# A change to a kernel

A Trainium2 kernel in raw Bass. Each change is traced through the code before it is run; then its result is given, and at the end why.

## The inputs

From the reference program:

~~~python
D_MODEL = 1024
BATCH = 1
SEQ = 128
DEPTH = 1
DEC_BATCH = 1
DEC_SEQ = 1024
PAST_LEN = 128
GRID_W = 64
POOL_GROUPS = 4
POOL_GROUP_DIM = D_MODEL // 8
POOL_DIM = POOL_GROUPS * POOL_GROUP_DIM
POOL_WINDOWS = (2, 4, 8, 16)
DN_HEADS = 8
DN_HEAD_DIM = D_MODEL // DN_HEADS
DN_DIM = DN_HEADS * DN_HEAD_DIM
CONV_K = 5
CHUNK = 64
N_BRANCH = 2
N_EXPERTS = 16
EXPERT_DIM = D_MODEL
EC_FACTOR = 2
EPS = 1e-6
OFF_POOL = 0
OFF_Q = OFF_POOL + POOL_DIM
OFF_K = OFF_Q + DN_DIM
OFF_V = OFF_K + DN_DIM
OFF_G = OFF_V + DN_DIM
OFF_BETA = OFF_G + DN_DIM
OFF_ALPHA = OFF_BETA + 2 * DN_HEADS
OFF_MERGE = OFF_ALPHA + 2 * DN_HEADS
IN_COLS = OFF_MERGE + N_BRANCH * D_MODEL
kernel_name = "hybrid_pool_deltanet_ec_diffusion_step"
_drawn_inputs = setup_inputs
def setup_inputs(seed: int = 0) -> dict:
    key = jax.random.key(seed)
    ks = jax.random.split(key, 26)
    f32 = jnp.float32
    def nrm(k, shape, scale):
        return jax.random.normal(k, shape, f32) * scale
    st_shape = (DEC_BATCH, DEPTH, DN_HEADS, DN_HEAD_DIM, DN_HEAD_DIM)
    a_log = jnp.log(jax.random.uniform(ks[10], (DEPTH, 2, DN_HEADS), f32, 1.0, 16.0))
    dt = jax.random.uniform(ks[11], (DEPTH, 2, DN_HEADS), f32, 1e-3, 1e-1)
    dt_bias = dt + jnp.log(-jnp.expm1(-dt))
    return {
        "x_prompt": nrm(ks[0], (BATCH, SEQ, D_MODEL), 1.0),
        "x_sample": nrm(ks[1], (DEC_BATCH, DEC_SEQ, D_MODEL), 1.0),
        "state_dn_fwd": nrm(ks[2], st_shape, 0.5),
        "state_dn_bwd": nrm(ks[3], st_shape, 0.5),
        "c": nrm(ks[4], (DEC_BATCH, D_MODEL), 1.0),
        "c_ctx": nrm(ks[5], (D_MODEL,), 1.0),
        "ada_w": nrm(ks[6], (DEPTH, D_MODEL, 6 * D_MODEL), 0.02),
        "ada_b": nrm(ks[7], (DEPTH, 6 * D_MODEL), 0.02),
        "norm1_g": 1.0 + nrm(ks[8], (DEPTH, D_MODEL), 0.05),
        "norm2_g": 1.0 + nrm(ks[9], (DEPTH, D_MODEL), 0.05),
        "w_in": nrm(ks[12], (DEPTH, D_MODEL, IN_COLS), D_MODEL ** -0.5),
        "pool_w": nrm(ks[13], (DEPTH, POOL_GROUPS, POOL_GROUP_DIM, POOL_GROUP_DIM), POOL_GROUP_DIM ** -0.5),
        "pool_scale": 1.0 + nrm(ks[14], (DEPTH, POOL_DIM), 0.1),
        "pool_proj": nrm(ks[15], (DEPTH, POOL_DIM, D_MODEL), POOL_DIM ** -0.5),
        "dn_conv": nrm(ks[16], (DEPTH, CONV_K, 3 * DN_DIM), CONV_K ** -0.5),
        "dn_a_log": a_log,
        "dn_dt_bias": dt_bias,
        "dn_onorm_g": 1.0 + nrm(ks[17], (DEPTH, DN_HEAD_DIM), 0.05),
        "dn_proj": nrm(ks[18], (DEPTH, DN_DIM, D_MODEL), DN_DIM ** -0.5),
        "w_out": nrm(ks[19], (DEPTH, D_MODEL, D_MODEL), D_MODEL ** -0.5),
        "router_w": nrm(ks[20], (DEPTH, D_MODEL, N_EXPERTS), D_MODEL ** -0.5),
        "exp_w_gate": nrm(ks[21], (DEPTH, N_EXPERTS, D_MODEL, EXPERT_DIM), D_MODEL ** -0.5),
        "exp_w_up": nrm(ks[22], (DEPTH, N_EXPERTS, D_MODEL, EXPERT_DIM), D_MODEL ** -0.5),
        "exp_w_down": nrm(ks[23], (DEPTH, N_EXPERTS, EXPERT_DIM, D_MODEL), EXPERT_DIM ** -0.5),
        "final_norm_g": 1.0 + nrm(ks[24], (D_MODEL,), 0.05),
    }
def setup_inputs(seed=0):
    import zlib
    import numpy as np
    out = dict(_drawn_inputs(seed))
    spreads = {}
    factors = {'state_dn_fwd': 6.441,
     'state_dn_bwd': 5.19,
     'norm2_g': 3.198,
     'pool_scale': 2.74,
     'dn_onorm_g': 7.294}
    for name, (base, spread) in spreads.items():
        noise = np.random.default_rng([zlib.crc32(name.encode()), seed]).standard_normal(out[name].shape)
        drawn = base * np.exp(spread * noise) if base else spread * noise
        out[name] = jnp.asarray(drawn.astype(out[name].dtype))
    for name, factor in factors.items():
        out[name] = (out[name] * factor).astype(out[name].dtype)
    return out
~~~

## The kernel

This version passes the check below. Parts that the changes do not touch are left out, as marked.

~~~python
from contextlib import ExitStack
import numpy as np
import concourse.bass as bass
from concourse import mybir
ALU = mybir.AluOpType
ACT = mybir.ActivationFunctionType
F32 = mybir.dt.float32
F16 = mybir.dt.float16
U32 = mybir.dt.uint32
AX_X = mybir.AxisListType.X
P = 128
D = 1024
KD = D // P
CTX, LAT = 128, 1024
T = CTX + LAT
NT = T // P
# ... lines 17 to 20 left out
GRID_H = LAT // GRID_W
TAPS = 5
PAD = TAPS // 2
E = 16
CAP_L, CAP_C = 2 * LAT // E, 2 * CTX // E
CAP = CAP_L + CAP_C
NQ = 4
QD = D // NQ
QROWS = NQ * CAP_C
# ... lines 30 to 32 left out
OFF_K = OFF_Q + D
OFF_V = OFF_K + D
OFF_G = OFF_V + D
OFF_BETA = OFF_G + D
OFF_ALPHA = OFF_BETA + 2 * H
OFF_MERGE = OFF_ALPHA + 2 * H
IN_COLS = OFF_MERGE + 2 * D
LEVELS = (2, 4, 8, 16, 32, 64)
SIDE = 2 * KD + NG
SIDE_LOOP = 2 * (H - 1)
PW = CTX + LAT + 4 * PAD
CW = PW - 2 * PAD
LAT0 = CTX + 2 * PAD
LN_EXP = "natural_log_exp_and_others"
ROW_ADA_B, ROW_NORM1, ROW_PSCALE, ROW_ONORM, ROW_CCTX, ROW_C, ROW_NORM2 = 0, 48, 56, 60, 61, 69, 77
# ... lines 48 to 54 stand in the diff
}
def tcol(t):
    return 0 if t == 0 else LAT0 + (t - 1) * P
def build(nc, a, out_p, out_s, out_sf, out_sb, dbg=None, stop=99):
    ctx = ExitStack()
    with ctx:
        sems = {}
        def sem(name):
            if name not in sems:
                sems[name] = ctx.enter_context(nc.semaphore(name))
            return sems[name]
        def reach(step):
            return sem(next(f"{e}_once" for e, steps in ONCE.items() if step in steps)), 1
        def at_step(step):
            e = next(e for e, steps in ONCE.items() if step in steps)
            return sem(f"{e}_once"), ONCE[e].index(step) + 1
        dve_steps = [0]
        WORDS = (nc.sbuf_usable_end - nc.sbuf_base) // 4 - 64
        arena = ctx.enter_context(nc.sbuf_tensor("arena", [P, WORDS], F32))
        banks = [ctx.enter_context(nc.psum_tensor(f"bank{i}", [P, 512], F32)) for i in range(8)]
        at_word = [0]
        def take(n):
            o = at_word[0]
            at_word[0] += n
            assert at_word[0] <= WORDS, (at_word[0], WORDS)
            return arena[:, o:o + n]
        NCG = 4
        CG = P // NCG
        mod_dram = nc.dram_tensor("mod_dram", (2, 6 * D), F32).ap()
        b_dram = nc.dram_tensor("b_dram", (H * P, T), F32).ap()
        g_dram = nc.dram_tensor("g_dram", (2 * H, T), F32).ap()
        xn_dram = nc.dram_tensor("xn_dram", (T, D), F32).ap()
        x2_dram = nc.dram_tensor("x2_dram", (T, D), F32).ap()
        side_dram = nc.dram_tensor("side_dram", (SIDE * P, T), F32).ap()
        ident, ones, tri_f, tri_b = (take(P) for _ in range(4))
# ... lines 90 to 105 left out
        PERSIST = at_word[0]
        hT = take(KD * T)
        hT3 = hT.rearrange("p (k t) -> p k t", k=KD)
        BT_AT = at_word[0]
        HEADS_AT = at_word[0] + KD * T
        block = ctx.enter_context(nc.Block())
        at_word[0] = BT_AT
# ... lines 113 to 117 left out
        half = lambda: v3(take(T // 2).bitcast(F16))
# ... lines 119 to 122 left out
        ATTN_AT = at_word[0] - BT_AT
# ... lines 124 to 128 left out
        nL, nLlo = [half() for _ in range(2)], [half() for _ in range(2)]
        Xs, Ys, Zs = ([half() for _ in range(2)] for _ in range(3))
# ... lines 131 to 136 left out
        HEADS_END = at_word[0]
        HEADS_END_MAX = HEADS_END
        at_word[0] = BT_AT + ATTN_AT
        bT3 = take(KD * T).rearrange("p (k t) -> p k t", k=KD)
        at_word[0] = BT_AT
        w_dn = [take(KD * 512).rearrange("p (k n) -> p k n", k=KD) for _ in range(2)]
        assert at_word[0] <= BT_AT + 4 * KD * P + 4 * PW
        at_word[0] = BT_AT + EARLY
        x_all = take(NT * D).rearrange("p (t d) -> p t d", t=NT)
        NSLOT = 4
        SET = 2 * D
# ... lines 148 to 163 left out
        def sync1(sp):
            sp.dma_start(rows_in[ROW_CCTX:ROW_CCTX + KD, :], a["c_ctx"].rearrange("(r p) -> r p", p=P)).then_inc(sem("consts_in"), 16)
            sp.dma_start(rows_in[ROW_C:ROW_C + KD, :], a["c"].rearrange("b (r p) -> (b r) p", p=P)).then_inc(sem("consts_in"), 16)
            for i, name in enumerate(("ident", "ones", "tri_f", "tri_b")):
                sp.dma_start((ident, ones, tri_f, tri_b)[i], a["consts"][i]).then_inc(sem("consts_in"), 16)
# ... lines 169 to 177 left out
            for t in range(1, NT):
# ... lines 179 to 181 left out
                sp.dma_start(x_all[:, t, :], a["x_sample"][0, (t - 1) * P:t * P, :]).then_inc(sem(f"tile_in{t}"), 16)
# ... lines 183 to 187 left out
            sp.wait_ge(*at_step("silu_zero"))
# ... lines 189 to 222 left out
        def modulate_act(act, span):
            act.wait_ge(*at_step("modT_ready"))
            for j in SPAN_USES[span]:
                c, k, half_ = H_USES[j]
                if j % 2 == 1:
                    act.wait_ge(sem("xT_filled"), j + 1)
                    n, at = (CTX, 0) if c == 0 else (512, CTX + 512 * half_)
                    nc.scalar.activation(hT3[:, k, at:at + n], banks[2 + j % HB][:, 0:n], ACT.Identity,
                                         scale=amp3[:, c, k:k + 1], bias=modT3[:, c, k:k + 1]).then_inc(sem("hT_drained_act"), 1)
        def modulate_dve(dve, span):
            for j in SPAN_USES[span]:
                c, k, half_ = H_USES[j]
                if j % 2 == 0:
                    dve.wait_ge(sem("xT_filled"), j + 1)
                    n, at = (CTX, 0) if c == 0 else (512, CTX + 512 * half_)
                    nc.vector.tensor_scalar(hT3[:, k, at:at + n], banks[2 + j % HB][:, 0:n], amp3[:, c, k:k + 1], modT3[:, c, k:k + 1],
                                            ALU.mult, ALU.add).then_inc(sem("hT_drained_dve"), 1)
# ... lines 240 to 254 left out
        def sync3(sp):
            sp.wait_ge(*at_step("gT_ready"))
            sp.dma_start(g_dram, gT_rows[0:2 * H, :]).then_inc(sem("g_saved"), 16)
            sp.wait_ge(*at_step("part1_ready"))
# ... lines 259 to 262 left out
        def pe_modulation(pe):
            pe.wait_ge(sem("consts_in"), N_CONSTS)
            nc.tensor.transpose(banks[0][:, 0:N_ROWS], rows_in[0:N_ROWS, :], ident[0:N_ROWS, 0:N_ROWS])
            nc.tensor.transpose(banks[0][:, 128:128 + CONV_ROWS], convr_in[0:CONV_ROWS, :], ident[0:CONV_ROWS, 0:CONV_ROWS]).then_inc(*reach("cols_T"))
            pe.wait_ge(*at_step("silu_c_ready"))
            ada_set(pe, 0, range(KD))
            pe.wait_ge(*at_step("part0_ready"))
            turn_part(pe, banks[7], part[0]).then_inc(*reach("mod1_T"))
        def pe_beta_alpha(pe):
# ... lines 272 to 276 left out
            last.then_inc(*reach("bd_filled"))
        def pe_token_columns(pe):
            pe.wait_ge(*at_step("bdT_ready"))
            for t in range(NT):
                last = nc.tensor.matmul(tokcols[:, t, :], bdT[:, t * P:(t + 1) * P], sel4, start=True, stop=True)
            last.then_inc(*reach("bd_T"))
        def pe_decay_sums(pe):
            pe.wait_ge(*at_step("g_ready"))
            for d, tri in enumerate((tri_f, tri_b)):
                nc.tensor.matmul(banks[5][:, d * NT * H:(d + 1) * NT * H], tri, tab["g"][:, :, d * H:(d + 1) * H], start=True, stop=True)
            nc.tensor.matmul(banks[5][:, 2 * NT * H:4 * NT * H], ones, tab["g"].rearrange("p t d -> p (t d)"), start=True, stop=True).then_inc(*reach("gsum_filled"))
        def pe_decay_rows(pe):
            pe.wait_ge(*at_step("gc_ready"))
            for t in range(NT):
                last = nc.tensor.transpose(banks[2 + t // 3][0:2 * H, (t % 3) * P:(t % 3 + 1) * P], tab["gc"][:, t, :], ident)
            last.then_inc(*reach("gT_filled"))
        def pe_shift2(pe):
            pe.wait_ge(*at_step("part1_ready"))
            turn_part(pe, banks[0], part[1]).then_inc(*reach("mod2_T"))
        def pe_gate2(pe):
            pe.wait_ge(*at_step("part2_ready"))
            turn_part(pe, banks[5], part[2]).then_inc(*reach("mod3_T"))
        def act1(act):
            act.wait_ge(*at_step("cols_ready"))
            act.wait_ge(*at_step("silu_zero"))
            nc.scalar.activation(silu3.rearrange("p k m -> p m k")[:, 0:2, :], cols2, ACT.Silu).then_inc(*reach("silu_c_ready"))
            act.preload_act_table_set(LN_EXP)
        def norm1_act(act, span):
            for t in SPAN_TILES[span]:
                act.wait_ge(sem(f"tile_in{t}"), 16)
                nc.scalar.activation(bdT[:, 0:D], x_all[:, t, :], ACT.Square, accum_out=small[:, 8 + t:9 + t]).then_inc(sem("act_step"), 1)
                act.wait_ge(sem("act_step"), 2 * t + 1)
                nc.scalar.activation(small[:, 20:21], small[:, 8 + t:9 + t], ACT.Ln, scale=1.0 / D, bias=eps_c).then_inc(sem("act_step"), 1)
                act.wait_ge(sem("act_step"), 2 * t + 2)
                nc.scalar.activation(small[:, 8 + t:9 + t], small[:, 20:21], ACT.Exp, scale=-0.5).then_inc(sem("x_rstd"), 1)
        def act_beta(act):
            act.wait_ge(*at_step("bd_T"))
            nc.scalar.activation(tab["beta"], tokcols[:, :, 0:2 * H], ACT.Exp, scale=-1.0)
            act.wait_ge(sem("bd_in"), 48)
            nc.scalar.activation(alog_rows, alog_rows, ACT.Exp).then_inc(*reach("sig_exp"))
        def act_softplus(act):
            act.wait_ge(*at_step("absz"))
            nc.scalar.activation(tab["tmp2"], tab["tmp2"], ACT.Exp, scale=-1.0).then_inc(sem("act_step"), 1)
            nc.scalar.activation(tab["gcb"], tab["gcb"], ACT.Ln)
            act.wait_ge(sem("act_step"), 2 * NT + 1)
            nc.scalar.activation(tab["tmp2"], tab["tmp2"], ACT.Ln, bias=one_c).then_inc(*reach("softplus_ln"))
        def act_decays(act):
            act.wait_ge(*at_step("gc_ready"))
            nc.scalar.activation(tab["kd"], tab["kd"], ACT.Exp)
            nc.scalar.activation(tab["dl"], tab["tmp"], ACT.Exp)
            nc.scalar.activation(tab["ndec"], tab["gc"], ACT.Exp).then_inc(*reach("g_exp"))
        def step(dve, ins):
            dve_steps[0] += 1
            ins.then_inc(sem("dve_step"), 1)
            dve.wait_ge(sem("dve_step"), dve_steps[0])
        def dve1(dve):
            nc.vector.memset(bias_part[0], 0.0)
            nc.vector.memset(bias_part[1], 0.0)
            nc.vector.memset(silu_c, 0.0).then_inc(*reach("silu_zero"))
# ... lines 336 to 338 left out
            dve.wait_ge(*at_step("cols_T"))
            nc.vector.tensor_copy(cols, banks[0][:, 0:N_ROWS])
            nc.vector.tensor_copy(conv_w, banks[0][:, 128:128 + CONV_ROWS]).then_inc(*reach("cols_ready"))
# ... lines 342 to 349 left out
            nc.vector.tensor_copy(part[0], MOD_BANK[:, 0:512]).then_inc(*reach("part0_ready"))
            dve.wait_ge(*at_step("mod1_T"))
# ... lines 352 to 358 left out
            last.then_inc(*reach("modT_ready"))
            dve.wait_ge(*at_step("modT_ready"))
        def norm1_dve(dve, span):
            for t in SPAN_TILES[span]:
                dve.wait_ge(sem("x_rstd"), t + 1)
                nc.vector.tensor_scalar(x_all[:, t, :], x_all[:, t, :], small[:, 8 + t:9 + t], None, ALU.mult).then_inc(sem("xn_ready"), 1)
        def dve_beta_alpha(dve):
            dve.wait_ge(*at_step("bd_filled"))
            for b, (at, n_) in enumerate(SPAN3):
                last = nc.vector.tensor_copy(bdT[:, at:at + n_], banks[2 + b][:, 0:n_])
            last.then_inc(*reach("bdT_ready"))
        def dve_beta(dve):
            dve.wait_ge(*at_step("sig_exp"))
# ... lines 372 to 375 left out
            nc.vector.tensor_tensor(tab["tmp2"], tab["tmp2"], tab["tmp"], ALU.max).then_inc(*reach("absz"))
        def dve_decay(dve):
            dve.wait_ge(*at_step("softplus_ln"))
            step(dve, nc.vector.scalar_tensor_tensor(tab["g"], tab["tmp"], 0.0, tab["tmp2"], ALU.max, ALU.add))
            step(dve, nc.vector.tensor_tensor(tab["g"], tab["g"], alog_rows.unsqueeze(1).to_broadcast([P, NT, 2 * H]), ALU.mult))
            nc.vector.tensor_scalar(tab["g"], tab["g"], -1.0, None, ALU.mult).then_inc(*reach("g_ready"))
        def dve_decay_sums(dve):
            dve.wait_ge(*at_step("gsum_filled"))
# ... lines 384 to 388 left out
            nc.vector.tensor_tensor(tab["kd"], tab["tmp"], tab["gc"], ALU.subtract).then_inc(*reach("gc_ready"))
        def dve_decay_rows(dve):
            dve.wait_ge(*at_step("g_exp"))
            nc.vector.tensor_scalar(tab["ndec"], tab["ndec"], -1.0, None, ALU.mult)
            nc.vector.tensor_tensor(tab["kd"], tab["kd"], tab["beta"], ALU.mult)
            dve.wait_ge(*at_step("gT_filled"))
            for b in range(3):
                last = nc.vector.tensor_copy(gT_rows[0:2 * H, b * 384:(b + 1) * 384], banks[2 + b][0:2 * H, 0:384])
            last.then_inc(*reach("gT_ready"))
        def dve_part(dve, g):
            dve.wait_ge(sem("ada_used"), (g + 1) * KD)
            dve.wait_ge(sem("adab_in"), 16 * (2 * NCG + 1))
            nc.vector.tensor_tensor(part[g], MOD_BANK[:, 0:512], bias_part[g - 1], ALU.add).then_inc(*reach(f"part{g}_ready"))
        def dve_shift2(dve):
            dve.wait_ge(*at_step("mod2_T"))
# ... lines 404 to 406 left out
        def dve_gate2(dve):
            dve.wait_ge(*at_step("mod3_T"))
# ... lines 409 to 467 left out
        def project(pe, h, order, name, k):
# ... lines 469 to 481 left out
            ins = nc.tensor.matmul(unit_bank(order, name)[:, 0:n], w[:, k, :], hT3[:, k, at:at + n], start=(k == 0), stop=(k == KD - 1))
# ... lines 483 to 521 left out
        def load_decay_and_state(sp, h, what="both"):
# ... lines 523 to 587 left out
        up_turned, both = Xs
# ... lines 589 to 722 left out
        def body_act(act, h, last_h=False):
# ... lines 724 to 776 left out
            def halves(n):
                d, g = n // 3, n % 3
                act.wait_ge(sem("nl_masked"), 6 * h + n + 1)
                nc.scalar.activation(flat(nL[d], g), flat(Yf[d], g), ACT.Copy).then_inc(sem("nL_ready"), 1)
            def copy(d, name, dst, g, dt=F32):
                filled(act, h, d, name, g)
                src = TRI[d][g] if dt == F32 else TRI[d][g].bitcast(dt)
                nc.scalar.activation(flat(dst, g), src[:, 0:384], ACT.Copy).then_inc(sem(f"drained{d}_act"), 1)
            def keep(g):
                nc.scalar.activation(flat(low_old, g), flat(low, g), ACT.Copy).then_inc(sem("low_kept"), 1)
# ... lines 787 to 809 left out
            def new_values(t):
                for d in range(2):
# ... lines 812 to 814 left out
                    nc.scalar.activation(scan[:, 1, d, :], TRI[d][1][:, 0:P], ACT.Copy).then_inc(sem(f"vn_ready{d}"), 1)
            def outputs(t):
                for d in range(2):
                    act.wait_ge(sem(f"o_filled{d}"), h * NT + t + 1)
                    nc.scalar.activation(kq[d][:, tile_at(d, t), :], TRI[d][2][:, 0:P], ACT.Copy, scale=q_norm[:, tile_at(d, t):tile_at(d, t) + 1]).then_inc(sem(f"o_drained{d}"), 1)
# ... lines 820 to 831 left out
            nc.scalar.activation(orow, orow, ACT.Ln, scale=1.0 / P, bias=eps_c).then_inc(sem("o_ln"), 1)
            act.wait_ge(sem("o_ln"), h + 1)
            nc.scalar.activation(orow, orow, ACT.Exp, scale=-0.5).then_inc(sem("o_rstd"), 1)
# ... lines 835 to 841 left out
        def conv_tap(dve, h, j, tap):
            if tap == 0:
                name = ("q2", "k2", "v2")[j]
                dve.wait_ge(sem("pj_drained"), FIRST.index(name) + 1 if isinstance(h, int) and h == 0 else unit_at(h - 1, name))
            else:
                dve.wait_ge(sem("tap_done"), h * (3 * (TAPS - 1)) + (CONV_TURN.index(j) - 1) * (TAPS - 1) + tap)
            w = conv_w[:, bass.ds(tap * 3 * H + j * H + h, 1)]
            if tap == 0:
                ins = nc.vector.tensor_scalar(conv_to[j][:, 0:CW], raw[j][:, 0:CW], w, None, ALU.mult)
            else:
                ins = nc.vector.scalar_tensor_tensor(conv_to[j][:, 0:CW], raw[j][:, tap:tap + CW], w, conv_to[j][:, 0:CW], ALU.mult, ALU.add)
            ins.then_inc(sem("tap_done" if tap < TAPS - 1 else "conv_done"), 1)
        def body_dve(dve, h, last_h=False):
# ... lines 855 to 865 left out
            nc.vector.tensor_tensor(kT[:, LAT0:LAT0 + LAT], kT[:, LAT0:LAT0 + LAT], k_square[:, CTX:T], ALU.mult).then_inc(sem("k_normed"), 1)
# ... lines 867 to 872 left out
            for d in range(2):
                dve.wait_ge(sem("decay_masked"), 2 * h + d + 1)
                for g in range(3):
                    filled(dve, h, 0, "kk", g)
                    nc.vector.scalar_tensor_tensor(Yf[d][:, 3 * g:3 * g + 3, :], TRI[0][g][:, 0:384].rearrange("p (t c) -> p t c", t=3), -1.0,
                                                   dm[d][:, 3 * g:3 * g + 3, :], ALU.mult, ALU.mult).then_inc(sem("triangles" if d == 0 else "drained0_dve"), 1)
            for g in range(3):
                dve.wait_ge(sem("triangles"), 8 * h + g + 3)
                dve.wait_ge(sem("drained0_dve"), drained_count(h, 0, "kk", g))
                nc.vector.tensor_tensor(flat(both, g), flat(Yf[0], g), flat(Yf[1], g), ALU.add).then_inc(sem("triangles"), 1)
# ... lines 883 to 887 left out
            for d in range(2):
                dve.wait_ge(sem("grow_exp"), 2 * h + d + 1)
                nc.vector.tensor_tensor(grow[d][:, 0:CTX], qT[:, 0:CTX], grow[d][:, 0:CTX], ALU.mult)
                nc.vector.tensor_tensor(grow[d][:, CTX:T], qT[:, LAT0:LAT0 + LAT], grow[d][:, CTX:T], ALU.mult).then_inc(sem("qd_ready"), 1)
# ... lines 892 to 921 left out
            for d in range(2):
                for g in range(3):
                    filled(dve, h, d, "res", g)
                    nc.vector.tensor_tensor(Zs[d][:, 3 * g:3 * g + 3, :], TRI[d][g][:, 0:384].rearrange("p (t c) -> p t c", t=3),
                                            ident.unsqueeze(1).to_broadcast([P, 3, P]), ALU.add).then_inc(sem(f"drained{d}_dve"), 1)
            for d in range(2):
                for g in range(3):
                    filled(dve, h, d, "fix", g)
                    nc.vector.tensor_tensor(flat(Yf[d], g), TRI[d][g][:, 0:384], flat(Xs[d], g), ALU.add).then_inc(sem(f"drained{d}_dve"), 1)
            dve.wait_ge(sem("attn_ready"), 2 * h + 2)
            def remainder(t):
                for d in range(2):
                    ti = tile_at(d, t)
                    dve.wait_ge(sem(f"kS_filled{d}"), h * (NT - 1) + t)
                    nc.vector.scalar_tensor_tensor(scan[:, 0, d, :], TRI[d][0][:, 0:P], tab["ndec"][:, ti, bass.ds(h + d * H, 1)],
                                                   vtok[:, ti, :], ALU.mult, ALU.add).then_inc(sem(f"R_ready{d}"), 1)
            def state(t):
                for d in range(2):
# ... lines 940 to 944 left out
                    else:
                        nc.vector.scalar_tensor_tensor(S[d][1], S[d][1], tab["dl"][:, ti, bass.ds(h + d * H, 1)], TRI[d][0][:, 0:P], ALU.mult, ALU.add).then_inc(sem(f"S_upd{d}"), 1)
# ... lines 947 to 962 left out
            nc.vector.tensor_reduce(orow, kq[1], AX_X, ALU.add).then_inc(sem("o_sumsq"), 1)
            dve.wait_ge(sem("o_rstd"), h + 1)
            nc.vector.tensor_tensor(kq[0], kq[0], orow.unsqueeze(2).to_broadcast([P, NT, P]), ALU.mult).then_inc(sem("o_normed"), 1)
# ... lines 966 to 968 left out
            for g in range(3):
                filled(dve, h, 0, "oT", g)
                if g == 0:
                    nc.vector.scalar_tensor_tensor(b_out[:, 0:P], TRI[0][0][:, 0:P], on, gateT[:, 0:P], ALU.mult, ALU.mult)
                    nc.vector.scalar_tensor_tensor(b_out[:, P:3 * P], TRI[0][0][:, P:3 * P], on, gateT[:, LAT0:LAT0 + 2 * P], ALU.mult, ALU.mult).then_inc(sem("drained0_dve"), 1)
                else:
                    at = tcol(3 * g)
                    nc.vector.scalar_tensor_tensor(b_out[:, 3 * g * P:(3 * g + 3) * P], TRI[0][g][:, 0:3 * P], on, gateT[:, at:at + 3 * P], ALU.mult, ALU.mult).then_inc(sem("drained0_dve"), 1)
# ... lines 977 to 992 left out
        def body_pool(pool, h):
# ... lines 994 to 1006 left out
            for d in range(2):
# ... lines 1008 to 1012 left out
                nc.gpsimd.tensor_tensor(attnT[d], kq[1], dm[d], ALU.mult).then_inc(sem("attn_ready"), 1)
            for d in range(2):
                pool.wait_ge(sem(f"o_drained{d}"), (h + 1) * NT)
            nc.gpsimd.tensor_tensor(kq[0], kq[0], kq[1], ALU.add).then_inc(sem("o_added"), 1)
            pool.wait_ge(sem("o_added"), h + 1)
            nc.gpsimd.tensor_tensor(kq[1], kq[0], kq[0], ALU.mult).then_inc(sem("o_squared"), 1)
# ... lines 1019 to 1130 left out
            from_later["vector"](dve)
        @block.gpsimd
        def _(pool):
            if stop >= 4:
                with pool.Fori(0, H) as h:
                    body_pool(pool, h)
            from_later["gpsimd"](pool)
def later(nc, a, v, out_p, out_s, dbg, stop):
    dve_steps = v["dve_steps"]
# ... lines 1140 to 1145 stand in the diff
    mod_dram, xn_dram, x2_dram, side_dram = v["mod_dram"], v["xn_dram"], v["x2_dram"], v["side_dram"]
    COLS = ((0, CTX), (CTX, 512), (CTX + 512, 512))
    OPEN_AT = BT_AT + 2 * KD * 512
    BT_FROM = BT_AT + v["ATTN_AT"]
    BACK_AT = BT_FROM + KD * T
    at_word[0] = PERSIST
    mixT = take(KD * T)
    mixT3 = mixT.rearrange("p (k t) -> p k t", k=KD)
    assert at_word[0] <= BT_AT
    at_word[0] = OPEN_AT
# ... lines 1156 to 1163 left out
    assert at_word[0] <= BT_FROM
    at_word[0] = OPEN_AT
    w_outs = take(KD * D).rearrange("p (k n) -> p k n", k=KD)
    assert at_word[0] <= BT_FROM
    NL = 4
    at_word[0] = BACK_AT
# ... lines 1170 to 1175 left out
    at_word[0] = BT_AT
    w_pp = take(NG * D).rearrange("p (g n) -> p g n", g=NG)
# ... lines 1178 to 1217 left out
    def pe5(pe):
        pe.wait_ge(sem("b_ready"), H)
        pe.wait_ge(sem("b_in"), 16)
        for n in range(MIX_UNITS):
            dt, c = n // NTC, n % NTC
            half, col = dt // 4, (dt % 4) * P
            if c == 0 and dt % 4 == 0:
                pe.wait_ge(sem(f"w_dn_in{half}"), 16)
            if n >= RING:
                pe.wait_ge(sem("mix_drained"), n - RING + 1)
            for k in range(KD):
                last = nc.tensor.matmul(banks[n % RING][:, 0:CH], w_dn[half][:, k, col:col + P], bT3[:, k, c * CH:(c + 1) * CH], start=(k == 0), stop=(k == KD - 1))
# ... lines 1230 to 1250 left out
    def act5(act):
        for g in range(NG):
            sigmoid(act, 2 * g)
            sigmoid(act, 2 * g + 1)
            if g == 0:
                act.wait_ge(*at_step("halo_zero"))
# ... lines 1257 to 1259 left out
            nc.scalar.activation(ctxbuf[0][:, HALO:HALO + CTX], u[:, 0:CTX], ACT.Copy)
            nc.scalar.activation(colbuf[0][:, :, HALO:HALO + GRID_W], u[:, CTX:T].rearrange("p (r c) -> p r c", c=GRID_W), ACT.Copy).then_inc(sem("u_padded"), 1)
# ... lines 1262 to 1264 left out
    def p4_out(act, g):
        act.wait_ge(sem("p4_filled"), g + 1)
        for b, (at, n) in enumerate(COLS):
            last = nc.scalar.activation(p4[:, g, at:at + n], banks[4 + b][:, 0:n], ACT.Copy, scale=cols[:, ROW_PSCALE + g:ROW_PSCALE + g + 1])
# ... lines 1269 to 1272 left out
    def mix_b(dve, n):
# ... lines 1274 to 1277 left out
        nc.vector.tensor_tensor(mixT[:, dt * T + c * CH:dt * T + (c + 1) * CH], sg[dt % NL][:, c * CH:(c + 1) * CH], banks[n % RING][:, 0:CH], ALU.mult).then_inc(sem("mix_drained"), 1)
    def dve5(dve):
        n = dve_steps
        def step(ins):
            n[0] += 1
            ins.then_inc(sem("dve_step"), 1)
            dve.wait_ge(sem("dve_step"), n[0])
# ... lines 1285 to 1339 left out
        nc.vector.memset(ctxbuf[0], 0.0).then_inc(*reach("halo_zero"))
        nc.vector.memset(router, 0.0).then_inc(*reach("router_zero"))
# ... lines 1342 to 1350 left out
    def dve6(dve):
        def mix_a(n):
# ... lines 1353 to 1357 left out
            nc.vector.tensor_tensor(g_, g_, banks[n % RING][:, 0:CH], ALU.mult).then_inc(sem("mix_prod"), 1)
        def mix_sum(n):
# ... lines 1360 to 1362 left out
            nc.vector.tensor_tensor(mixT[:, at:at + CH], mixT[:, at:at + CH], sg[dt % NL][:, c * CH:(c + 1) * CH], ALU.add).then_inc(sem("mix_drained"), 1)
# ... lines 1364 to 1368 left out
    at_word[0] = BT_AT
# ... lines 1370 to 1377 left out
    gates_l, gates_c, idx_l, idx_c = take(E), take(E), take(E).bitcast(U32), take(E).bitcast(U32)
# ... lines 1379 to 1382 left out
    ROUTE_AT, ROUTE_END = BT_AT, at_word[0]
# ... lines 1384 to 1386 left out
    at_word[0] = BT_FROM
# ... lines 1388 to 1391 left out
    at_word[0] = BACK_AT
# ... lines 1393 to 1411 left out
    def sync7(sp):
        sp.wait_ge(sem("br_filled"), MIX_UNITS)
        for c in range(2):
            sp.dma_start(gate1_row[c], mod_dram[c:c + 1, 2 * D:3 * D].to_broadcast([P, D])).then_inc(sem("rows_in"), 16)
        sp.wait_ge(*at_step("router_zero"))
# ... lines 1417 to 1428 left out
    def pe7(pe):
        pe.wait_ge(sem("w_out_in"), 16)
        pe.wait_ge(sem("mix_drained"), MIX_ALL)
        def project(i, half, ks=range(KD)):
# ... lines 1433 to 1437 left out
            if half == 1 and ks[-1] == KD - 1:
                last.then_inc(sem("y_filled"), 1)
# ... lines 1440 to 1455 left out
        def turn_affinities(g):
            pe.wait_ge(sem("aff_ready"), g + 1)
            for n, i in enumerate(GROUPS[g]):
                last = nc.tensor.transpose(AFF_BANK[g][0:E, n * P:(n + 1) * P], af3[:, i, :], ident)
# ... lines 1460 to 1486 left out
    def act7(act):
        act.preload_act_table_set(LN_EXP)
        act.wait_ge(*at_step("gate2_ready"))
        for i in range(NT):
# ... lines 1491 to 1494 left out
            nc.scalar.activation(prod[s], x_t[s], ACT.Square, accum_out=ssum[i % 2]).then_inc(sem("act_step"), 1)
            act.wait_ge(sem("act_step"), ACT_PRO + 2 * i + 1)
            nc.scalar.activation(lnb[i % 2], ssum[i % 2], ACT.Ln, scale=1.0 / D, bias=eps_c).then_inc(sem("act_step"), 1)
            act.wait_ge(sem("act_step"), ACT_PRO + 2 * i + 2)
            nc.scalar.activation(rstd[i % 2], lnb[i % 2], ACT.Exp, scale=-0.5).then_inc(sem("rstd2"), 1)
# ... lines 1500 to 1503 left out
            nc.scalar.activation(xn_t[s], x_t[s], ACT.Copy, scale=rstd[i % 2]).then_inc(sem("xn_ready2"), 1)
# ... lines 1505 to 1507 left out
            for k in range(KD):
                last = nc.scalar.activation(h2T[s][:, k, :], banks[4 + k // 4][:, (k % 4) * P:(k % 4 + 1) * P], ACT.Identity,
                                            scale=amp2T[:, c, k:k + 1], bias=modT3[:, c, 3 * KD + k:3 * KD + k + 1])
# ... lines 1511 to 1514 left out
            nc.scalar.activation(routed[i % 2], banks[7][:, 0:P], ACT.Copy).then_inc(sem("routed_ready"), 1)
# ... lines 1516 to 1519 left out
    def dve7(dve):
        n = dve_steps
        def step(ins):
            n[0] += 1
            ins.then_inc(sem("dve_step"), 1)
            dve.wait_ge(sem("dve_step"), n[0])
        dve.wait_ge(sem("rows_in"), ROWS_ALL)
        def residual(i):
            c, s = min(TILE[i], 1), i % XR
            dve.wait_ge(sem("y_filled"), i + 1)
            if i >= 2:
                dve.wait_ge(sem("rstd2"), i - 1)
            for half in range(2):
                last = nc.vector.tensor_tensor(prod[s][:, half * 512:(half + 1) * 512], banks[2 * (i % 2) + half][:, 0:512], gate1_row[c][:, half * 512:(half + 1) * 512], ALU.mult)
# ... lines 1534 to 1536 left out
            nc.vector.tensor_tensor(x_t[s], x_t[s], prod[s], ALU.add).then_inc(sem("x1_ready"), 1)
# ... lines 1538 to 1543 left out
        def affinities(g):
            at, to = GROUPS[g][0], GROUPS[g][-1] + 1
            dve.wait_ge(sem("route_exp"), g + 1)
            step(nc.vector.tensor_reduce(sm[:, at:to], af3[:, at:to, :], AX_X, ALU.add))
            step(nc.vector.reciprocal(sm[:, at:to], sm[:, at:to]))
            nc.vector.tensor_tensor(af3[:, at:to, :], af3[:, at:to, :], sm[:, at:to].unsqueeze(2).to_broadcast([P, to - at, E]), ALU.mult).then_inc(sem("aff_ready"), 1)
# ... lines 1550 to 1596 left out
        step(nc.vector.tensor_tensor(first[0:E, :], vals3[0][0:E, :], tv[0:E, :], ALU.is_ge))
        step(nc.vector.tensor_scalar(ti_[0:E, :], ti_[0:E, :], float(NL2 * P), None, ALU.add))
        step(nc.vector.tensor_tensor(idxf3[0][0:E, :], idxf3[0][0:E, :], ti_[0:E, :], ALU.subtract))
        step(nc.vector.tensor_tensor(idxf3[0][0:E, :], idxf3[0][0:E, :], first[0:E, :], ALU.mult))
        step(nc.vector.tensor_tensor(idxf3[0][0:E, :], idxf3[0][0:E, :], ti_[0:E, :], ALU.add))
        nc.vector.tensor_scalar(idxf3[0][0:E, :], idxf3[0][0:E, :], float(CTX), None, ALU.add)
        nc.vector.tensor_tensor(vals3[0][0:E, :], vals3[0][0:E, :], tv[0:E, :], ALU.max)
        for q in range(NQ):
            nc.vector.tensor_copy(vals_q[0:E, q * CAP_C:(q + 1) * CAP_C], vals3[2][0:E, :])
            last = nc.vector.tensor_scalar(idx_q[0:E, q * CAP_C:(q + 1) * CAP_C], idxf3[2][0:E, :], float(NQ), float(q), ALU.mult, ALU.add)
        last.then_inc(*reach("topk_ready"))
    at_word[0] = ROUTE_END
    def dve8(dve):
        dve.wait_ge(*at_step("topkT_filled"))
        nc.vector.tensor_copy(gates_l, banks[3][:, 0:E])
        nc.vector.tensor_copy(gates_c[0:QROWS, :], banks[3][0:QROWS, E:2 * E])
        nc.vector.tensor_copy(idx_l, banks[3][:, 2 * E:3 * E])
        nc.vector.tensor_copy(idx_c[0:QROWS, :], banks[3][0:QROWS, 3 * E:4 * E]).then_inc(*reach("routes_ready"))
    def pe8(pe):
        pe.wait_ge(*at_step("topk_ready"))
        nc.tensor.transpose(banks[3][:, 0:E], vals3[0][0:E, :], ident[0:E, 0:E])
# ... lines 1618 to 1623 stand in the diff
    xs_l, xs_c = take(D), take(QD)
    xsT = take(KD * CAP).rearrange("p (k c) -> p k c", k=KD)
    hid = take(KD * CAP).rearrange("p (k c) -> p k c", k=KD)
    sil = [take(CAP) for _ in range(2)]
    ysT = take(KD * CAP_L).rearrange("p (k c) -> p k c", k=KD)
    ys_l, ys_c = take(D), take(QD)
    NJ = QD // P
    ysT_c = take(KD * CAP_C).rearrange("p (j r) -> p j r", j=NJ)
    WMATS = ((0, 0), (1, 0), (0, 1), (1, 1), (2, 0), (2, 1))
    def load_unit(sp, e, u_):
        m, half = WMATS[u_]
        src = a[("exp_w_gate", "exp_w_up", "exp_w_down")[m]][0].rearrange("e k n -> (e k) n")[bass.ds(e * D, D), half * HALF:(half + 1) * HALF]
        sp.dma_start(w_unit[u_], src.rearrange("(k p) n -> p k n", p=P)).then_inc(sem(f"unit_in{u_}"), 16)
    def sync9(sp):
# ... lines 1638 to 1643 left out
        with sp.Fori(0, E - 1) as e:
            for name, units in (("gu_filled", (0, 1, 2, 3)), ("dn_filled", (4, 5))):
                for u_ in units:
                    half = WMATS[u_][1]
                    sp.wait_ge(sem(name), e * KD + (half + 1) * (KD // 2))
                    load_unit(sp, e + 1, u_)
    def gather(pool, e):
# ... lines 1651 to 1653 left out
        nc.gpsimd.indirect_dma_start(xs_c[0:QROWS, :], None, xn_quarters, bass.IndirectOffsetOnAxis(ap=idx_now[0][0:QROWS, 1:2], axis=0)).then_inc(sem("xs_in"), 16)
    def scatter(pool, e):
        pool.wait_ge(sem("ys_ready"), e + 1)
        alone(pool)
        nc.gpsimd.indirect_dma_start(x2_dram, bass.IndirectOffsetOnAxis(ap=idx_now[1][:, 0:1], axis=0), ys_l, None, compute_op=ALU.add).then_inc(sem("scattered"), 16)
        nc.gpsimd.indirect_dma_start(x2_quarters, bass.IndirectOffsetOnAxis(ap=idx_now[1][0:QROWS, 1:2], axis=0), ys_c[0:QROWS, :], None, compute_op=ALU.add).then_inc(sem("scattered"), 16)
        pool.wait_ge(sem("scattered"), e * 32 + 32)
        alone(pool)
        nc.gpsimd.memset(small[:, 3:4], 0.0).then_inc(sem("scatter_free"), 1)
    def pool9(pool):
        for s in range(XR):
            n_s = len(range(s, NT, XR))
            pool.wait_ge(sem(f"tile_out{s}"), 32 * n_s)
        pool.sem_inc(sem("scatter_free"), 1)
        gather(pool, 0)
        gather(pool, 1)
        with pool.Fori(1, E - 1) as e:
# ... lines 1671 to 1677 stand in the diff
            pe.wait_ge(sem("ysT_drained"), e - 1)
        for k in range(KD):
            o = (k % 4) * P
            nc.tensor.transpose(banks[k // 4][:, o:o + CAP_L], xs_l[:, k * P:(k + 1) * P], ident)
        for j in range(NJ):
            last = nc.tensor.transpose(banks[2][:, j * QROWS:(j + 1) * QROWS], xs_c[0:QROWS, j * P:(j + 1) * P], ident[0:QROWS, 0:QROWS])
        last.then_inc(sem("xsT_filled"), 1)
    def turn_out(pe, e):
        pe.wait_ge(sem("dn_drained"), e * KD + KD + 2)
        for dt in range(KD):
            o = (dt % 4) * P
            nc.tensor.transpose(banks[dt // 4][:, o:o + P], ysT[:, dt, 0:CAP_L], ident)
        for j in range(NJ):
            last = nc.tensor.transpose(banks[7][0:QROWS, j * P:(j + 1) * P], ysT_c[:, j, :], ident)
        last.then_inc(sem("ysT_filled"), 1)
    def body9_pe(pe, e, first=False, last_e=False):
        pe.wait_ge(sem("xsT_ready"), e + 1)
        for f in range(KD):
            half, col = f // 4, (f % 4) * P
            if f % 4 == 0:
                pe.wait_ge(sem(f"unit_in{2 * half}"), 16 * e + 16)
                pe.wait_ge(sem(f"unit_in{2 * half + 1}"), 16 * e + 16)
            pe.wait_ge(sem("gu_drained"), e * KD + f + 1)
            for m in range(2):
                for k in range(KD):
                    last = nc.tensor.matmul(banks[3 + f % 2][:, m * CAP:(m + 1) * CAP], w_unit[2 * half + m][:, k, col:col + P], xsT[:, k, :], start=(k == 0), stop=(k == KD - 1))
# ... lines 1704 to 1706 left out
        if not last_e:
            turn_in(pe, e + 1, first)
        for dt in range(KD):
            half, col = dt // 4, (dt % 4) * P
            if dt == 0:
                pe.wait_ge(sem("gu_drained"), e * KD + KD + 2)
            if dt % 4 == 0:
                pe.wait_ge(sem(f"unit_in{4 + half}"), 16 * e + 16)
            pe.wait_ge(sem("dn_drained"), e * KD + dt + 1)
            for k in range(KD):
                last = nc.tensor.matmul(banks[5 + dt % 2][:, 0:CAP], w_unit[4 + half][:, k, col:col + P], hid[:, k, :], start=(k == 0), stop=(k == KD - 1))
            last.then_inc(sem("dn_filled"), 1)
    def pe9(pe):
        turn_in(pe, 0, True)
        body9_pe(pe, 0, first=True)
        with pe.Fori(1, E - 1) as e:
# ... lines 1723 to 1728 stand in the diff
        for k in ks:
            nc.scalar.activation(xsT[:, k, 0:CAP_L], banks[k // 4][:, (k % 4) * P:(k % 4 + 1) * P], ACT.Identity,
                                 scale=amp2T[:, 1, k:k + 1], bias=modT3[:, 1, 3 * KD + k:3 * KD + k + 1])
            q, j = k // NJ, k % NJ
            last = nc.scalar.activation(xsT[:, k, CAP_L:CAP], banks[2][:, j * QROWS + q * CAP_C:j * QROWS + (q + 1) * CAP_C], ACT.Identity,
                                        scale=amp2T[:, 0, k:k + 1], bias=modT3[:, 0, 3 * KD + k:3 * KD + k + 1])
        if ks[-1] == KD - 1:
            last.then_inc(sem("xsT_ready"), 1)
    def body9_act(act, e, last_e=False):
# ... lines 1738 to 1743 stand in the diff
            nc.scalar.activation(ysT_c[:, dt % NJ, dt // NJ * CAP_C:(dt // NJ + 1) * CAP_C], banks[5 + dt % 2][:, CAP_L:CAP], ACT.Copy, scale=modT3[:, 0, 5 * KD + dt:5 * KD + dt + 1]).then_inc(sem("dn_drained"), 1)
            if not last_e and dt < KD // 2:
                evac_in(act, e + 1, range(2 * dt, 2 * dt + 2))
    def act9(act):
        act.wait_ge(*at_step("gate2_ready"))
        evac_in(act, 0)
# ... lines 1750 to 1755 stand in the diff
    def weigh(dve, e):
        dve.wait_ge(sem("ysT_filled"), e + 1)
        dve.wait_ge(sem("scatter_free"), e + 1)
        nc.vector.tensor_copy(idx_now[1][:, 0:1], idx_l[:, bass.ds(e, 1)])
        nc.vector.tensor_copy(idx_now[1][0:QROWS, 1:2], idx_c[0:QROWS, bass.ds(e, 1)])
        for half in range(2):
            nc.vector.tensor_scalar(ys_l[:, half * 512:(half + 1) * 512], banks[half][:, 0:512], gates_l[:, bass.ds(e, 1)], None, ALU.mult)
        nc.vector.tensor_scalar(ys_c[0:QROWS, :], banks[7][0:QROWS, 0:QD], gates_c[0:QROWS, bass.ds(e, 1)], None, ALU.mult).then_inc(sem("ys_ready"), 1)
        nc.vector.memset(small[:, 4:5], 0.0).then_inc(sem("ysT_drained"), 1)
    def body9_dve(dve, e, first=False, last_e=False):
        if not last_e:
            dve.wait_ge(sem("xsT_filled"), e + 1)
            set_gather_idx(e + 1)
        for f in range(KD):
            dve.wait_ge(sem("sil_ready"), e * KD + f + 1)
# ... lines 1771 to 1795 stand in the diff
            dst = out_p[0] if t == 0 else out_s[0, (t - 1) * P:t * P, :]
            sp.wait_ge(sem("yf_ready"), t + 1)
            sp.dma_start(dst, xf[t]).then_inc(sem("y_out"), 16)
        sp.wait_ge(sem("y_out"), 16 * NT)
# ... lines 1800 to 1829 stand in the diff
        if stop >= 6:
            sync6(sp)
            sync7(sp)
        if stop >= 9:
            sync9(sp)
            sync10(sp)
    def f_pe(pe):
        if stop >= 5:
            pe5(pe)
# ... lines 1839 to 1872 left out
_OUTS = [(1, CTX, D), (1, LAT, D), (1, 1, H, P, P), (1, 1, H, P, P)]
def shape_constants():
    i = np.arange(P)
    r, c = i[:, None], i[None, :]
    consts = np.stack([r == c, np.ones((P, P)), r <= c, r >= c]).astype(np.float32)
# ... lines 1878 to 1903 left out
~~~

## The check

Each version is built for the chip and then run in the instruction-level simulator with its race detector on. The run must end, and the outputs must be finite and agree with the reference within bounds. A version can fail by a data race, a semaphore race, a deadlock, NaN or inf, wrong values, a read of memory that it has not written, or a refusal by the build. The simulator fills memory that was never written with NaN and refuses most reads of bytes that still belong to an earlier tile.

## Change 1, to the kernel above

~~~diff
--- before.py
+++ after.py
@@ -48,7 +48,7 @@
 N_ROWS = 85
 CONV_ROWS = TAPS * 3 * H
 ONCE = {
-    "pe": ["cols_T", "mod1_T", "bd_filled", "bd_T", "gsum_filled", "mod2_T", "gT_filled", "mod3_T", "topkT_filled"],
+    "pe": ["cols_T", "mod1_T", "bd_filled", "bd_T", "gsum_filled", "mod2_T", "gT_filled", "mod3_T", "topkT_filled", "ramp_filled"],
     "act": ["silu_c_ready", "sig_exp", "softplus_ln", "g_exp"],
     "dve": ["silu_zero", "cols_ready", "part0_ready", "modT_ready", "bdT_ready", "absz", "g_ready", "part1_ready", "gc_ready",
             "gT_ready", "part2_ready", "gate2_ready", "halo_zero", "router_zero", "topk_ready", "routes_ready"],
@@ -1140,6 +1140,7 @@
     alone, reach, at_step = v["alone"], v["reach"], v["at_step"]
     sem, take, at_word, banks, arena = v["sem"], v["take"], v["at_word"], v["banks"], v["arena"]
     ident, cols, modT3, small, eps_c = v["ident"], v["cols"], v["modT3"], v["small"], v["eps_c"]
+    ones, tri_f = v["ones"], v["tri_f"]
     hT3, sel4, NCG, CG, amp2T = v["hT3"], v["sel4"], v["NCG"], v["CG"], v["amp2T"]
     bT3, w_dn = v["bT3"], v["w_dn"]
     HEADS_END, BT_AT, PERSIST = v["HEADS_END"], v["BT_AT"], v["PERSIST"]
@@ -1618,6 +1619,7 @@
         nc.tensor.transpose(banks[3][0:QROWS, E:2 * E], vals_q[0:E, :], ident[0:E, 0:E])
         nc.tensor.transpose(banks[3][:, 2 * E:3 * E], idxf3[0][0:E, :], ident[0:E, 0:E])
         nc.tensor.transpose(banks[3][0:QROWS, 3 * E:4 * E], idx_q[0:E, :], ident[0:E, 0:E]).then_inc(*reach("topkT_filled"))
+        nc.tensor.matmul(banks[7][:, 0:P], ones, tri_f, start=True, stop=True).then_inc(*reach("ramp_filled"))
     NU = 6
     HALF = D // 2
     w_unit = [take(KD * HALF).rearrange("p (k n) -> p k n", k=KD) for _ in range(NU)]
@@ -1671,7 +1673,6 @@
             gather(pool, e + 1)
             scatter(pool, e - 1)
         scatter(pool, E - 2)
-        scatter(pool, E - 1)
     def turn_in(pe, e, first=False):
         pe.wait_ge(sem("xs_in"), 32 * e + 32)
         if not first:
@@ -1723,6 +1724,23 @@
             body9_pe(pe, e)
         body9_pe(pe, E - 1, last_e=True)
         turn_out(pe, E - 1)
+        pe.wait_ge(sem("ys_ready"), E + 1)
+        for i in range(NT):
+            pair = PAIRS[i % len(PAIRS)]
+            if i >= len(PAIRS):
+                pe.wait_ge(sem("x_summed"), i - len(PAIRS) + 1)
+            whole = i in BY_TENSOR
+            if whole:
+                pe.wait_ge(sem(f"tile_in{i}"), 16 + 16)
+                for half in range(2):
+                    nc.tensor.matmul(pair[half][:, 0:512], ident, xf[i][:, half * 512:(half + 1) * 512], start=True, stop=False)
+            if i == 0:
+                for q in range(NQ):
+                    last = nc.tensor.matmul(pair[q // 2][:, q % 2 * QD:(q % 2 + 1) * QD], place_c[0:QROWS, q, :], ys_c[0:QROWS, :], start=True, stop=True)
+            else:
+                for half in range(2):
+                    last = nc.tensor.matmul(pair[half][:, 0:512], place_l[:, i - 1, :], ys_l[:, half * 512:(half + 1) * 512], start=not whole, stop=True)
+            last.then_inc(sem("y_filled"), 1)
     def evac_in(act, e, ks=range(KD)):
         if ks[0] == 0:
             act.wait_ge(sem("xsT_filled"), e + 1)
@@ -1738,6 +1756,8 @@
         for f in range(KD):
             act.wait_ge(sem("gu_filled"), e * KD + f + 1)
             nc.scalar.activation(sil[f % 2], banks[3 + f % 2][:, 0:CAP], ACT.Silu).then_inc(sem("sil_ready"), 1)
+        if last_e:
+            act.preload_act_table_set(LN_EXP)
         for dt in range(KD):
             act.wait_ge(sem("dn_filled"), e * KD + dt + 1)
             nc.scalar.activation(ysT[:, dt, 0:CAP_L], banks[5 + dt % 2][:, 0:CAP_L], ACT.Copy, scale=modT3[:, 1, 5 * KD + dt:5 * KD + dt + 1])
@@ -1750,6 +1770,9 @@
         with act.Fori(0, E - 1) as e:
             body9_act(act, e)
         body9_act(act, E - 1, True)
+        act.wait_ge(sem("ysT_filled"), E)
+        act.wait_ge(sem("scattered"), 32 * (E - 1))
+        nc.scalar.activation(ys_l[:, 0:512], banks[0][:, 0:512], ACT.Copy, scale=gates_l[:, E - 1:E]).then_inc(sem("ys_ready"), 1)
     def set_gather_idx(e):
         nc.vector.tensor_copy(idx_now[0][:, 0:1], idx_l[:, bass.ds(e, 1)])
         nc.vector.tensor_copy(idx_now[0][0:QROWS, 1:2], idx_c[0:QROWS, bass.ds(e, 1)]).then_inc(sem("gather_idx"), 1)
@@ -1771,25 +1794,49 @@
             nc.vector.tensor_tensor(hid[:, f, :], sil[f % 2], banks[3 + f % 2][:, CAP:2 * CAP], ALU.mult).then_inc(sem("gu_drained"), 1)
             if f == 2 and not first:
                 weigh(dve, e - 1)
+    def place_last(dve):
+        def step(ins):
+            dve_steps[0] += 1
+            ins.then_inc(sem("dve_step"), 1)
+            dve.wait_ge(sem("dve_step"), dve_steps[0])
+        nc.vector.tensor_copy(chosen[:, 0:1], idx_l[:, E - 1:E])
+        step(nc.vector.tensor_copy(chosen[0:QROWS, 1:2], idx_c[0:QROWS, E - 1:E]))
+        for q in range(NQ):
+            last = nc.vector.tensor_scalar(chosen[0:QROWS, 2 + q:3 + q], chosen[0:QROWS, 1:2], float(NQ - q), 1.0 / NQ, ALU.add, ALU.mult)
+        step(last)
+        for t in range(1, NT):
+            nc.vector.tensor_scalar(place_l[:, t - 1, :], ramp, float(t * P - 1), chosen[:, 0:1], ALU.add, ALU.is_equal)
+        for q in range(NQ):
+            nc.vector.tensor_scalar(place_c[0:QROWS, q, :], ramp[0:QROWS, :], chosen[0:QROWS, 2 + q:3 + q], None, ALU.is_equal)
     def dve9(dve):
         for name, k in (("gu_drained", 2), ("dn_drained", 2)):
             dve.sem_inc(sem(name), k)
         dve.wait_ge(*at_step("routes_ready"))
         set_gather_idx(0)
+        dve.wait_ge(*at_step("ramp_filled"))
+        nc.vector.tensor_copy(ramp, banks[7][:, 0:P])
         body9_dve(dve, 0, first=True)
         with dve.Fori(1, E - 1) as e:
             body9_dve(dve, e)
+        place_last(dve)
         body9_dve(dve, E - 1, last_e=True)
-        weigh(dve, E - 1)
+        dve.wait_ge(sem("ysT_filled"), E)
+        dve.wait_ge(sem("scattered"), 32 * (E - 1))
+        nc.vector.tensor_scalar(ys_c[0:QROWS, :], banks[7][0:QROWS, 0:QD], gates_c[0:QROWS, E - 1:E], None, ALU.mult)
+        nc.vector.tensor_scalar(ys_l[:, 512:1024], banks[1][:, 0:512], gates_l[:, E - 1:E], None, ALU.mult).then_inc(sem("ys_ready"), 1)
     fin_row = take(D)
-    at_word[0] = ROUTE_END
+    place_l = take(LAT).rearrange("p (t c) -> p t c", c=P)
+    place_c = take(NQ * P).rearrange("p (q c) -> p q c", q=NQ)
+    chosen, ramp = take(8), take(P)
+    sqf = take(D)
+    fss, fln, frs = take(NT), take(NT), take(NT)
+    at_word[0] = PERSIST
     xf = [take(D) for _ in range(NT)]
-    sqf = [take(D) for _ in range(2)]
-    fss, fln, frs = take(NT), take(NT), take(NT)
-    BY_VECTOR = (2, 5, 8)
+    PAIRS = ((banks[2], banks[3]), (banks[4], banks[5]), (banks[0], banks[1]), (banks[6], banks[7]))
+    BY_TENSOR = (2, 5)
     def sync10(sp):
         sp.dma_start(fin_row, a["final_norm_g"].rearrange("(o d) -> o d", o=1).to_broadcast([P, D])).then_inc(sem("rows_in"), 16)
-        sp.wait_ge(sem("scattered"), 32 * E)
+        sp.wait_ge(sem("scattered"), 32 * (E - 1))
         for t in range(NT):
             sp.dma_start(xf[t], x2_dram[t * P:(t + 1) * P, :]).then_inc(sem(f"tile_in{t}"), 16)
         for t in range(NT):
@@ -1800,30 +1847,45 @@
         for d in range(2):
             sp.wait_ge(sem(f"S_out{d}"), 16 * (H + 1))
     def act10(act):
-        act.preload_act_table_set(LN_EXP)
         n = ACT_PRO + 2 * NT
         for t in range(NT):
-            if t in BY_VECTOR:
-                act.wait_ge(sem("sq_summed"), BY_VECTOR.index(t) + 1)
-            else:
-                act.wait_ge(sem(f"tile_in{t}"), 16 + 16)
-                n += 1
-                nc.scalar.activation(sqf[0], xf[t], ACT.Square, accum_out=fss[:, t:t + 1]).then_inc(sem("act_step"), 1)
-                act.wait_ge(sem("act_step"), n)
+            if t in BY_TENSOR:
+                act.wait_ge(sem("y_filled"), NT + t + 1)
+                pair = PAIRS[t % len(PAIRS)]
+                for half in range(2):
+                    last = nc.scalar.activation(xf[t][:, half * 512:(half + 1) * 512], pair[half][:, 0:512], ACT.Copy)
+                last.then_inc(sem("x_summed"), 1)
+            act.wait_ge(sem("x_summed"), t + 1)
+            n += 1
+            nc.scalar.activation(sqf, xf[t], ACT.Square, accum_out=fss[:, t:t + 1]).then_inc(sem("act_step"), 1)
+            act.wait_ge(sem("act_step"), n)
             n += 1
             nc.scalar.activation(fln[:, t:t + 1], fss[:, t:t + 1], ACT.Ln, scale=1.0 / D, bias=eps_c).then_inc(sem("act_step"), 1)
             act.wait_ge(sem("act_step"), n)
             nc.scalar.activation(frs[:, t:t + 1], fln[:, t:t + 1], ACT.Exp, scale=-0.5).then_inc(sem("rstd2"), 1)
     def dve10(dve):
         dve.wait_ge(sem("rows_in"), ROWS_ALL + 16)
-        def square(t):
+        def add(t):
+            if t in BY_TENSOR:
+                return
             dve.wait_ge(sem(f"tile_in{t}"), 16 + 16)
-            nc.vector.scalar_tensor_tensor(sqf[1], xf[t], 1.0, xf[t], ALU.mult, ALU.mult, accum_out=fss[:, t:t + 1]).then_inc(sem("sq_summed"), 1)
-        for t in range(NT):
-            if t + 1 in BY_VECTOR:
-                square(t + 1)
+            dve.wait_ge(sem("y_filled"), NT + t + 1)
+            if t - 1 in BY_TENSOR:
+                dve.wait_ge(sem("x_summed"), t)
+            pair = PAIRS[t % len(PAIRS)]
+            for half in range(2):
+                at = half * 512
+                last = nc.vector.tensor_tensor(xf[t][:, at:at + 512], xf[t][:, at:at + 512], pair[half][:, 0:512], ALU.add)
+            last.then_inc(sem("x_summed"), 1)
+        def scale(t):
             dve.wait_ge(sem("rstd2"), NT + t + 1)
             nc.vector.scalar_tensor_tensor(xf[t], xf[t], frs[:, t:t + 1], fin_row, ALU.mult, ALU.mult).then_inc(sem("yf_ready"), 1)
+        for t in range(NT):
+            add(t)
+            if t >= 2:
+                scale(t - 2)
+        scale(NT - 2)
+        scale(NT - 1)
     def f_sync(sp):
         if stop >= 5:
             sync5(sp)
~~~

### Trace

1. The hunks in order.
- `ONCE["pe"]` gains a tenth step, `ramp_filled`; `ones` and `tri_f` come out of `v`.
- `pe8` gains a matmul into `banks[7][:, 0:P]`.
- `pool9` loses `scatter(pool, E - 1)`.
- `pe9` gains nine placing rounds over `PAIRS`, using `ys_ready`, `x_summed`, `tile_in` and `y_filled`.
- `body9_act` gains the LN_EXP preload, taken from `act10`; `act9` scales bank 0 into `ys_l[:, 0:512]`.
- `place_last` is new; `dve9` copies `ramp` and scales banks 7 and 1.
- The allocations change: `xf` moves to `PERSIST`; `place_l`, `place_c`, `chosen`, `ramp` and `sqf` follow `fin_row`.
- `sync10`, `act10` and `dve10` are rewritten around 15 scatters.

2. Ramp values. `matmul(banks[7][:, 0:P], ones, tri_f)` gives out[m, n] = sum over k of (k <= n), which is n + 1, since `tri_f` is `r <= c`. The contraction follows the Trainium skill's TensorE page, lhsT.T @ rhs. Both operands are SBUF fp32 and the output is 128 columns of one bank. `topkT_filled` is pe step 9 and `ramp_filled` is 10, incremented in that order in `pe8`, so the counts agree.

3. Does the ramp matmul hit live data in bank 7? Its printed stage-7 reader is `routed[i % 2]` from `banks[7][:, 0:P]` in ACT. `pe8` waits for `topk_ready`, which follows the affinities, which follow `route_exp`, and the routing values come from those reads. Afterwards DVE waits for `ramp_filled` and copies. The next PE write of bank 7 is `turn_out(0)`, after `dn_drained`, which depends on later DVE `gu_drained` increments. The bank is free on both sides.

4. Latent placing. `idxf3[0]` has `CTX` added, so `idx_l` is a row of `x2_dram`, t*128 + c. `place_l` tests (c + 1) + (t*128 - 1) against it: for t = 1, 128 + c; for t = 8, 1024 + c. lhsT is [128 slots, 128 tokens] and rhs is `ys_l` halves of 512. This is a one-hot sum over 128 slots, and `ys_l` is written on all partitions. Integers up to 1151 are exact in fp32.

5. Context placing. Slot row q'*16 + r holds 4*idx + q'. `chosen[:, 2 + q]` is (4*idx + q' + 4 - q)/4, which is idx + 1 only when q' = q and otherwise a non-integer. So `place_c[q]` selects its own quarter. The output is `pair[q // 2]`, columns q % 2 * 256, with K = 64, and `place_c[0:64]` and `ys_c[0:64]` are both written. Two `start=True` groups share bank 2. The PSUM page says such a start clears bits and not data, and each group is one matmul, so the first half survives.

6. `place_last` hazards. The two index copies are followed by `step`, the four scalings by `step(last)`, and only then are the columns used as pointer scalars. `dve_steps` is the shared list and the calls run in program order. `ramp` was copied much earlier; `body9_dve` has since waited on events that depend on later DVE increments. PE reads `place_l` only after the DVE `ys_ready`.

7. `ys_ready`. `weigh` runs for e = 0 to 14, giving 15; ACT and DVE add one each, giving 17 = `E + 1`. Could the ACT or DVE extra satisfy the pool's wait for 15 in `scatter(14)`? Both extras first wait for `scattered` 480 = 32*15, which needs that scatter to finish. The same wait protects `ys_l` and `ys_c` from the DMA still reading them. The pool loop scatters 0 to 13, then 14, and gathers up to 15, so 480 is reached.

8. Bank use at the end. ACT reads bank 0 while DVE reads 7, then 1: separate banks. PE then waits for 17, after every ACT and DVE read of expert 15. Rounds 0 to 3 take pairs (2,3), (4,5), (0,1), (6,7), all drained. Round 4 waits for `x_summed` 1, round 5 for 2, round 6 for 3, round 8 for 5; each is the reader of the same pair.

9. `x_summed` has two incrementing engines. DVE does t = 0, 1; ACT waits for 2 at t = 1 before its copy for t = 2; DVE waits for 3 before adding 3; DVE does 3, 4; ACT waits for 5 before doing 5; DVE waits for 6 before 6, 7, 8. Each prefix is unique. DVE `scale(0)` needs `rstd2` 10, from ACT t = 0, and ACT needs only `x_summed` 1. PE round 5 needs only 2. No cycle closes. `y_filled` rises from 9 by one a round, which matches `NT + t + 1`.

10. `xf` tiles 2 and 5. PE waits for `tile_in` 32, seeds with `ident` (start true, stop false), then adds with start false. ACT overwrites `xf[t]` only after `y_filled`, so PE has read it. The tile is then squared after its own `x_summed`. `act_step` rises by 2 per tile from `ACT_PRO + 2 * NT`, and the waits follow. Copy remains usable after the preload: the skill's ScalarE page puts copy in every set, and no Silu or other anchored function comes after it.

11. `xf` at `PERSIST` is 9*1024 = 9216 words, exactly `KD * T`, the `mixT` range ending at `BT_AT`. `mixT` was last read for the output projection, long before `scattered` 480. The route tables start at `BT_AT` and stay intact. The tail grows by 2723 words (1024 + 512 + 8 + 128 + 1024 + 27) after `fin_row`; `PERSIST` and `ROUTE_END` are not printed, so the total cannot be formed.

12. Does the early `ramp` copy touch bytes that a stage-7 store still reads? DVE waits only for `ramp_filled` there, while `pool9` alone visibly waits for all `tile_out`. A last `x_t` or `xn_t` store is not seen to precede the copy. The addresses of those buffers are in left-out lines, so an overlap is not shown. The later writes of `place_l` and `chosen` follow the gathers, hence follow `tile_out`.

13. Weighing. The arithmetic, counters and bank reuse close. The riskiest new access is the `ramp` copy: its PSUM side closes with `dve.wait_ge(*at_step("ramp_filled"))`, while its SBUF side and the unsummed space leave some risk of a race or refusal. The placing rounds close on `pe.wait_ge(sem("ys_ready"), E + 1)`. The printed lines show no fault, so a pass is forecast.

Verdict before the run: it passes the check (chance of passing: 70 in 100).

### Result

The version passed the check. It also gave the right result on a Trainium2 chip.

## Why change 1 passed

A near version failed with a data race:

~~~text
PsumBankConflict: PSUM bank conflict (core 0): PE WRITE(bank7) and the earlier DVE READ(bank7) both use PSUM bank 7, partitions 0-31, and nothing orders them: the earlier instruction is DVE instruction #1970 and engine PE is only synchronized with DVE instructions through #1952.
Prior Instruction I-8269 : DVE TensorScalarPtr out=[dt.float32@arena_set+49655:[[53157, 64], [1, 128]]] in=[dt.float32@bank7_set+384:[[512, 64], [1, 128]], dt.float32@arena_set+49788:[[53157, 64], [1, 1]]] op0=AluOpType.is_equal reverse0=False op1=AluOpType.bypass reverse1=False apply_transpose=False is_tensor_scalar_addr=False is_scalar_tensor_tensor=False is_tensor_tensor_scan=False negate_second_output=False 
[cut]
~~~

From that version to this one (the hunks that bear on the fault; 2 others are left out):

~~~diff
--- before.py
+++ after.py
@@ -1608,5 +1608,4 @@
         last.then_inc(*reach("topk_ready"))
     at_word[0] = ROUTE_END
-    RAMP = banks[7][:, 3 * P:4 * P]
     def dve8(dve):
         dve.wait_ge(*at_step("topkT_filled"))
@@ -1622,4 +1620,5 @@
         nc.tensor.transpose(banks[3][:, 2 * E:3 * E], idxf3[0][0:E, :], ident[0:E, 0:E])
         nc.tensor.transpose(banks[3][0:QROWS, 3 * E:4 * E], idx_q[0:E, :], ident[0:E, 0:E]).then_inc(*reach("topkT_filled"))
+        nc.tensor.matmul(banks[7][:, 0:P], ones, tri_f, start=True, stop=True).then_inc(*reach("ramp_filled"))
     NU = 6
     HALF = D // 2
@@ -1807,7 +1806,7 @@
         step(last)
         for t in range(1, NT):
-            nc.vector.tensor_scalar(place_l[:, t - 1, :], RAMP, float(t * P - 1), chosen[:, 0:1], ALU.add, ALU.is_equal)
+            nc.vector.tensor_scalar(place_l[:, t - 1, :], ramp, float(t * P - 1), chosen[:, 0:1], ALU.add, ALU.is_equal)
         for q in range(NQ):
-            nc.vector.tensor_scalar(place_c[0:QROWS, q, :], RAMP[0:QROWS, :], chosen[0:QROWS, 2 + q:3 + q], None, ALU.is_equal)
+            nc.vector.tensor_scalar(place_c[0:QROWS, q, :], ramp[0:QROWS, :], chosen[0:QROWS, 2 + q:3 + q], None, ALU.is_equal)
     def dve9(dve):
         for name, k in (("gu_drained", 2), ("dn_drained", 2)):
@@ -1815,4 +1814,6 @@
         dve.wait_ge(*at_step("routes_ready"))
         set_gather_idx(0)
+        dve.wait_ge(*at_step("ramp_filled"))
+        nc.vector.tensor_copy(ramp, banks[7][:, 0:P])
         body9_dve(dve, 0, first=True)
         with dve.Fori(1, E - 1) as e:
@@ -1827,5 +1828,5 @@
     place_l = take(LAT).rearrange("p (t c) -> p t c", c=P)
     place_c = take(NQ * P).rearrange("p (q c) -> p q c", q=NQ)
-    chosen = take(8)
+    chosen, ramp = take(8), take(P)
     sqf = take(D)
     fss, fln, frs = take(NT), take(NT), take(NT)
~~~

The fragile place is bank 7, where the ramp is made and where `turn_out` later writes `banks[7][0:QROWS, j * P:(j + 1) * P]`.

The near version left the ramp there as `RAMP = banks[7][:, 3 * P:4 * P]`, and `place_last` read it before expert 15's body. The message names a DVE `is_equal` on `bank7_set+384` with a scalar at word 49788. The output at 49655 plus 128 puts `chosen` at 49783, so the scalar is column 5: the `place_c` read for q = 3. Instruction 1970 is 18 after 1952, and `place_last` has 2 + 4 + 8 + 4 = 18 compute instructions, so PE was likely ordered only up to the instruction before it. The PE side is not named; likely it is `turn_out` for expert 14, whose call is left out. Its columns, 0 to 255, miss 384 to 511, but the PSUM page's rule is per bank and quadrant, and the message applies the same rule to partitions 0-31.

Here `nc.vector.tensor_copy(ramp, banks[7][:, 0:P])` stands before `body9_dve(dve, 0, first=True)`, and `place_last` reads SBUF. Expert 0's eight `gu_drained` increments follow the copy on DVE's strict FIFO queue. PE waits for `gu_drained` 10 before the down products that lead to `turn_out`. `ramp_filled` orders the copy after the matmul.

The trace in hindsight. The forecast was right. Step 3 decided it, by naming `turn_out(0)` as the next PE write of bank 7 and tying it to later DVE `gu_drained` increments; step 6 only touches the early copy.

Step 12's "DVE waits only for `ramp_filled` there" leaves out `routes_ready`, waited for earlier in `dve9`; that is DVE's own step and orders no store before the copy. Step 10 is false as worded in "no Silu or other anchored function comes after it": `act10` runs Ln and Exp after the preload, but both belong to the preloaded set.

The message closes step 11's open sum: `chosen` at 49783 puts `ramp` at 49791 and the last new word below 50970, within the printed row of 53157. The pass shows no race found at step 12's early copy; which buffers lie there stays unprinted. Step 3's order for the old ACT reader of bank 7 rested on left-out lines.

To carry over. When a value made by PE is kept for use much later, check which PE writes reach its PSUM bank meanwhile, in any column, and whether the last reader is ordered before them; a copy to SBUF early enough must itself precede an increment which that PE write awaits.
